# A change to a kernel

A Trainium2 kernel in raw Bass. Each change is traced through the code before it is run; then its result is given, and at the end why.

## The inputs

From the reference program:

~~~python
D_MODEL = 1024
BATCH = 1
SEQ = 256
DEPTH = 2
CTX_LEN = 256
GRID_W = 64
N_DIR = 2
N_BRANCH = 3
BRANCH_WIDTH = 512
RMS_EPS = 1e-6
NEG_INF = -1e30
RWKV_HEAD = 64
RWKV_HEADS = BRANCH_WIDTH // RWKV_HEAD
RWKV_DECAY_LORA = 64
RWKV_A_LORA = 64
RWKV_V_LORA = 32
RWKV_G_LORA = 128
RWKV_LNX_EPS = 64e-5
NA_HEAD = 64
NA_HEADS = BRANCH_WIDTH // NA_HEAD
NA_WIN_R = 8
NA_WIN_C = 16
NA_QC = 16
NA_BAND = NA_QC + NA_WIN_C
NA_NCB = GRID_W // NA_QC
MLSTM_HEADS = 4
MLSTM_DQK = 64
MLSTM_DV = BRANCH_WIDTH // MLSTM_HEADS
MLSTM_CHUNK = 64
GATE_CAP = 15.0
ROPE_ROT = MLSTM_DQK // 4
ROPE_BASE = 10000.0
N_EXPERTS = 64
TOP_K = 8
N_GROUPS = 8
TOPK_GROUPS = 4
D_EXPERT = 128
D_SHARED = 256
ROUTED_SCALE = 2.5
RWKV_COLS = 3 * BRANCH_WIDTH + N_DIR * RWKV_DECAY_LORA + N_DIR * RWKV_A_LORA + RWKV_G_LORA
NA_COLS = 3 * BRANCH_WIDTH
MLSTM_QK = MLSTM_HEADS * MLSTM_DQK
MLSTM_COLS = 2 * MLSTM_QK + 2 * BRANCH_WIDTH + 2 * N_DIR * MLSTM_HEADS
GATE_COLS = N_BRANCH * D_MODEL
~~~

The reference program's inputs, by name, type and shape:

~~~text
x: float32 [1, 256, 1024]
c: float32 [1, 1024]
ctx: float32 [1, 256, 1024]
c_ctx: float32 [1024]
w_ada: float32 [2, 1024, 6144]
b_ada: float32 [2, 6144]
norm1_g: float32 [2, 1024]
norm2_g: float32 [2, 1024]
w_in: float32 [2, 1024, 8080]
rw_mu: float32 [2, 1920]
rw_w0: float32 [2, 2, 512]
rw_w2: float32 [2, 2, 64, 512]
rw_a0: float32 [2, 2, 512]
rw_a2: float32 [2, 2, 64, 512]
rw_k_k: float32 [2, 512]
rw_k_a: float32 [2, 512]
rw_r_k: float32 [2, 8, 64]
rw_g2: float32 [2, 128, 512]
rw_lnx_g: float32 [2, 512]
rw_lnx_b: float32 [2, 512]
rw_v0: float32 [1, 512]
rw_v1: float32 [1, 512, 32]
rw_v2: float32 [1, 32, 512]
na_qn_g: float32 [2, 64]
na_kn_g: float32 [2, 64]
na_rpb: float32 [2, 8, 15, 31]
ml_i_bias: float32 [2, 2, 4]
ml_f_bias: float32 [2, 2, 4]
ml_norm_g: float32 [2, 512]
w_branch: float32 [2, 3, 512, 1024]
w_out: float32 [2, 1024, 1024]
moe_router: float32 [2, 1024, 64]
moe_bias: float32 [2, 64]
moe_w_gate: float32 [2, 64, 1024, 128]
moe_w_up: float32 [2, 64, 1024, 128]
moe_w_down: float32 [2, 64, 128, 1024]
sh_w_gate: float32 [2, 1024, 256]
sh_w_up: float32 [2, 1024, 256]
sh_w_down: float32 [2, 256, 1024]
~~~

## The kernel

This version passes the check below. Parts that the changes do not touch are left out, as marked.

~~~python
from contextlib import ExitStack
import numpy as np
import concourse.bass as bass
from concourse import mybir
F32 = mybir.dt.float32
U32 = mybir.dt.uint32
ALU = mybir.AluOpType
ACT = mybir.ActivationFunctionType
AX = mybir.AxisListType
P = 128
D = 1024
KD = D // P
SEQ = 256
CTX = 256
T = CTX + SEQ
DEPTH = 2
C = 512
KC = C // P
GRID_W = 64
HD = 64
HEADS = C // HD
L = 64
# ... lines 23 to 26 left out
E_ROUTED = 64
# ... lines 28 to 45 left out
R_T, K_T, V_T, WD_T, AD_T, GD_T, GATE_T = 0, 4, 8, 12, 13, 14, 15
NQ_T, NK_T, MQ_T, MK_T, MO_T = 0, 4, 8, 10, 12
PAR = {}
def _par_layout():
    at = 0
# ... lines 51 to 59 left out
    at = 0
# ... lines 61 to 69 left out
def constants():
    c = np.zeros((P, NCST), np.float32)
    def put(name, a):
        at, n = CST[name]
# ... lines 74 to 82 left out
    inv = (np.float32(10000.0) ** (-np.arange(16, dtype=np.float32) / np.float32(16))).astype(np.float32)
# ... lines 84 to 117 left out
    def __init__(self, sem, base=0):
        self.sem = sem
        self.base = base
    def at(self, n):
        return self.base + n
# ... lines 123 to 142 left out
    def cst(self, name, rows=P):
        at, n = CST[name]
        return self.cst_sb[0:rows, at:at + n]
    def par(self, l, name, rows=P):
        at, n = PAR[name]
# ... lines 148 to 153 left out
    at, g = {2: (1, "n1"), 3: (1, "n1"), 8: (4, "n2"), 9: (4, "n2")}[b]
    for s in range(2):
        last = dve.scalar_tensor_tensor(
            out=k.mod[:, l, s, b * 4:(b + 1) * 4], in0=k.mod[:, l, s, b * 4:(b + 1) * 4], scalar=1.0,
            in1=k.par(l, g)[:, b * 4 - at * KD:(b + 1) * 4 - at * KD], op0=ALU.add, op1=ALU.mult)
# ... lines 159 to 176 left out
        last = pe.matmul(out, k.gate_ring[:, v % k.slots, c], h[:, c], start=c == 0, stop=c == KD - 1)
    if c1 == KD:
        last.then_inc(k.ahead_done.sem, 1)
def gate_out(act, k, v, src):
    act.wait_ge(k.ahead_done.sem, k.ahead_done.at(v + 1))
    act.activation(k.gates[:, v], src, ACT.Copy).then_inc(k.ahead_out.sem, 1)
# ... lines 183 to 190 left out
def stage_start(nc, k, x, h, pr):
# ... lines 192 to 197 left out
    with ExitStack() as ctx:
        tmp = ctx.enter_context(nc.sbuf_tensor("start_tmp", [P, KD, T], F32))
# ... lines 200 to 205 left out
        ps = ctx.enter_context(nc.psum_tensor("mod_ps", [P, 2, 512], F32))
# ... lines 207 to 209 left out
        with nc.Block(no_gpsimd_drain=True) as block:
# ... lines 211 to 222 left out
            def _(act):
# ... lines 224 to 230 left out
                for j in range(ADA_FIRST):
                    act.wait_ge(block_done.sem, block_done.at(j + 1))
                    if j >= 2:
                        act.wait_ge(turned.sem, turned.at(j - 1))
                    act.activation(row[:, j % 2], ps[:, j % 2, 0:P], ACT.Copy).then_inc(row_out.sem, 1)
# ... lines 236 to 241 left out
            def _(pe):
# ... lines 243 to 249 left out
                def turn(j):
                    pe.wait_ge(row_out.sem, row_out.at(j + 1))
                    pe.transpose(psT[:, j, 0:P], row[:, j % 2], k.cst("ident")).then_inc(turned.sem, 1)
# ... lines 253 to 263 left out
            def _(dve):
# ... lines 265 to 272 left out
                for b in range(ADA_FIRST):
                    dve.wait_ge(turned.sem, turned.at(b + 1))
# ... lines 275 to 307 left out
def stage_norm(nc, k, l, x, h, t0, rt, xg, more_xg, sw):
# ... lines 309 to 314 left out
    M = len(segments) * E_ROUTED
    psScore, psBias = rt.bank[:, 1, 0:N], rt.bank[:, 0, 0:1]
    BY_DVE = 2
    with ExitStack() as ctx:
        tmp = ctx.enter_context(nc.sbuf_tensor(f"norm_tmp{l}", [P, KD, T], F32))
# ... lines 320 to 322 left out
        ps = ctx.enter_context(nc.psum_tensor(f"norm_ps{l}", [P, 512], F32))
        def parts(c):
            for s in range(2):
                if s * CTX >= t0:
                    cols = slice(s * CTX, (s + 1) * CTX)
                    yield (h[:, c, cols], tmp[:, c, cols], k.mod[:, l, s, 4 * KD + c:4 * KD + c + 1],
                           k.mod[:, l, s, 3 * KD + c:3 * KD + c + 1])
        with nc.Block(no_gpsimd_drain=True) as block:
            @block.sync
            def _(sp):
# ... lines 333 to 336 left out
                sp.dma_start(xg[:, 1:], xg[:, 0:1].broadcast_to([P, ROWS_AHEAD[l] - 3, D])).then_inc(k.cleared.sem, 16)
                sp.dma_start(more_xg, xg[:, 0:1].broadcast_to([P, 2, D])).then_inc(k.cleared.sem, 16)
# ... lines 339 to 364 left out
            def _(dve):
# ... lines 366 to 393 left out
                for j, half in enumerate(halves):
                    cols = slice(j * CTX, (j + 1) * CTX)
# ... lines 396 to 435 left out
def stage_projection(nc, k, l, h, pr, pn, vna, vml):
# ... lines 437 to 460 left out
        before = units[:len(pair_of)]
# ... lines 462 to 473 left out
    with ExitStack() as ctx:
        def sb(name, shape):
            return ctx.enter_context(nc.sbuf_tensor(f"win_{name}{l}", shape, F32))
        ps = ctx.enter_context(nc.psum_tensor(f"win_ps{l}", [P, NB, 512], F32))
        if NA:
            psA = ctx.enter_context(nc.psum_tensor(f"win_psA{l}", [P, 512], F32))
# ... lines 480 to 516 left out
        with nc.Block(no_gpsimd_drain=True) as block:
            @block.sync
            def _(sp):
                def load_ada(a):
                    if a >= 2:
                        sp.wait_ge(ada_summed.sem, ada_summed.at(a - 1))
                    src = k.d_ada[ada[a][0], ada[a][1]].rearrange("p (k n) -> p k n", k=KD)
                    for i in range(2):
                        sp.dma_start(halves[a % 2][i], src[:, i * HK:(i + 1) * HK]).then_inc(ada_in[a % 2].sem, 16)
# ... lines 526 to 589 left out
            def _(act):
                def row_out(a):
# ... lines 592 to 594 left out
                    act.activation(row[:, a % 2], psA[:, 0:P], ACT.Copy).then_inc(ada_out.sem, 1)
                for u, (pair, j, m) in enumerate(units):
                    q, n = first_done[u], 4 * j + m
                    act.wait_ge(done.sem, done.at(q + 1))
                    if pair:
                        if pair_of[u] >= 2:
                            act.wait_ge(taken.sem, taken.at(pair_of[u] - 1))
                        act.activation(p1[:, pair_of[u] % 2], ps[:, q % NB, 0:256], ACT.Copy).then_inc(act_out.sem, 1)
# ... lines 603 to 609 left out
            def _(dve):
# ... lines 611 to 659 left out
                if NA:
# ... lines 661 to 663 left out
                    dve.memset(psA[:], 0.0).then_inc(zeroed.sem, 1)
                else:
                    token_sums()
                for u, (pair, j, m) in enumerate(units):
                    p, q, n = pair_of[u], first_done[u], 4 * j + m
                    if pair:
                        own, one = tmp[:, p % 2], p1[:, p % 2]
# ... lines 671 to 681 left out
                        dve.tensor_tensor(own[:, 0], product("p6"), one, ALU.add).then_inc(dve_out.sem, 1)
                        dve.drain()
                        dve.memset(k.scratch[:, 0:1], 0.0).then_inc(taken.sem, 1)
                        dve.tensor_tensor(own[:, 1], product("p7"), own[:, 0], ALU.add).then_inc(dve_out.sem, 1)
# ... lines 686 to 715 left out
def stage_attention(nc, k, l, pn, vna, h1):
# ... lines 717 to 719 left out
    NU = len(units)
# ... lines 721 to 731 left out
    with ExitStack() as ctx:
# ... lines 733 to 756 left out
        with nc.Block(no_gpsimd_drain=True) as block:
# ... lines 758 to 772 left out
            def _(act):
                for i in range(NP):
                    act.activation(ksq[:, i], pn[:, NK_T + i], ACT.Square).then_inc(sq_done.sem, 1)
# ... lines 776 to 793 left out
                def turned_out(v):
                    for e in range(2):
# ... lines 796 to 799 left out
                        act.activation(pt[:, e, 0:n], psT[:, e, 0:n], ACT.Copy).then_inc(pt_out.sem, 1)
# ... lines 801 to 942 left out
def stage_mlstm(nc, k, l, pr, pn, vml, h1):
# ... lines 944 to 954 left out
    with ExitStack() as ctx:
# ... lines 956 to 981 left out
        psA = pp("psA", [P, 3, 512])
# ... lines 983 to 999 left out
        def sources(j, d):
            own = range(2) if j < 2 else range(2, 4)
            return [i for i in range(2) if j >= 2] + [i for i in own if (i <= j if d == 0 else i >= j)]
        with nc.Block(no_gpsimd_drain=True) as block:
# ... lines 1004 to 1022 left out
            def _(act):
# ... lines 1024 to 1047 left out
                for u, (h, d) in enumerate(units):
                    row = d * 4 + h
                    def diagonal(i):
                        act.wait_ge(arg_done.sem, arg_done.at(u + 1))
                        n, cols = w_at(i, i)
                        return act.activation(w[:, d, n, cols], arg[:, d, i * P:(i + 1) * P], ACT.Exp,
                                              bias=gT[:, i, row:row + 1])
                    def full(i, j):
                        n, cols = w_at(i, j)
# ... lines 1057 to 1061 left out
                    act.activation(bs[:, d, c0:T], psB[:, c0:T], ACT.Copy).then_inc(bs_done.sem, 1)
# ... lines 1063 to 1086 left out
            def _(dve):
# ... lines 1088 to 1114 left out
                def argue(u):
                    h, d = units[u]
                    dve.wait_ge(bs_done.sem, bs_done.at(u + 1))
                    dve.tensor_tensor(arg[:, d, c0:T].rearrange("p (j n) -> p j n", n=P),
                                      bs[:, d, c0:T].rearrange("p (j n) -> p j n", n=P),
                                      tri[:, d].unsqueeze(1).broadcast_to([P, NQ, P]), ALU.add).then_inc(arg_done.sem, 1)
# ... lines 1121 to 1173 left out
            def _(pe):
# ... lines 1175 to 1187 left out
                for i in range(6):
                    src = g[:, i * P:(i + 1) * P] if i < 4 else gc[:, (i - 4) * P:(i - 3) * P]
                    last = pe.transpose(psN[:, 0, i * 8:(i + 1) * 8], src, k.cst("ident", 8)[:, 0:8])
# ... lines 1191 to 1198 left out
                def scores(h):
# ... lines 1200 to 1203 left out
                    for i in range(2):
                        pe.matmul(psA[:, i, c0:T], pn[r:r + HD, kt, i * P:(i + 1) * P], pn[r:r + HD, qt, c0:T],
                                  start=True, stop=True)
                    for i in range(2):
                        last = pe.matmul(psA[:, 2, i * SEQ:(i + 1) * SEQ],
                                         pn[r:r + HD, kt, CTX + i * P:CTX + (i + 1) * P], pn[r:r + HD, qt, CTX:T],
                                         start=True, stop=True)
                    last.then_inc(qk_done.sem, 1)
                def mix(u):
# ... lines 1213 to 1215 left out
                    for j in TILES:
                        pe.wait_ge(pw_done.sem, pw_done.at(NG * u + (2 if j < 2 else NG)))
                        own = sources(j, d)
                        for i in own:
                            n, cols = w_at(i, j)
                            last = pe.matmul(num[:, j // 2, j % 2], pw[:, d, n, cols], vml[:, i, h],
                                             start=i == own[0], stop=i == own[-1])
# ... lines 1223 to 1247 left out
def stage_rwkv_features(nc, k, l, pr, pn, sg, aa, kk, ka, g, h):
# ... lines 1249 to 1272 left out
    with ExitStack() as ctx:
        def sb(name, shape):
            return ctx.enter_context(nc.sbuf_tensor(f"rf_{name}{l}", shape, F32))
# ... lines 1276 to 1279 left out
        reset = pn[:, NK_T + 2:NK_T + 4].rearrange("p a t -> p (a t)")[:, 0:T // L * (L + 1)].rearrange(
# ... lines 1281 to 1288 left out
        ps = ctx.enter_context(nc.psum_tensor(f"rf_ps{l}", [P, 4, 512], F32))
# ... lines 1290 to 1298 left out
        with nc.Block(no_gpsimd_drain=True) as block:
# ... lines 1300 to 1320 left out
            def _(act):
                def own(i):
# ... lines 1323 to 1326 left out
                def job(n):
# ... lines 1328 to 1333 left out
                    elif kind == "a":
                        last = act.activation(aa[:, d, c], ps[:, n % 4], ACT.Sigmoid,
                                              bias=k.par(l, "a0")[:, d * KC + c:d * KC + c + 1])
                    elif kind == "v1":
                        last = act.activation(low[:], ps[0:32, n % 4], ACT.Copy)
# ... lines 1339 to 1342 left out
                for i in range(4):
                    own(i)
# ... lines 1345 to 1347 left out
                for i in range(4, FIRST):
                    own(i)
                at = FIRST
                for n in range(G):
                    if n % 2 and at < NT:
                        own(at)
# ... lines 1354 to 1458 left out
            def _(pe):
# ... lines 1460 to 1473 left out
                for n, (kind, d, c) in enumerate(jobs):
# ... lines 1475 to 1481 left out
                    elif n >= 4 and d == 0:
                        pe.wait_ge(lora_out.sem, lora_out.at(n - 2))
                    o = ps[:, n % 4]
                    if kind in "wa":
                        src, wt = (pr[:, WD_T], w2) if kind == "w" else (pr[:, AD_T], a2)
                        r = d * HD
                        last = pe.matmul(o, wt[r:r + HD, c * P:(c + 1) * P], src[r:r + HD], start=True, stop=True)
                    elif kind == "g":
                        last = pe.matmul(o[:, first(GD_T):T], g2[:, c * P:(c + 1) * P], pr[:, GD_T, first(GD_T):T],
                                         start=True, stop=True)
                    elif kind == "v1":
# ... lines 1493 to 1496 left out
                        if c == 0:
                            pe.wait_ge(lora_out.sem, lora_out.at(n))
                        last = pe.matmul(o, v2[:, c * P:(c + 1) * P], low[:], start=True, stop=True)
                    last.then_inc(lora_done.sem, 1)
                    fill(BEFORE * KD + sum(map(pieces, range(n))), pieces(n))
        for x, n in zip((w_in, mix_done, sum_done, own_done, shifted, act_done, lora_done, lora_out, vf_moved, kk_raw,
                         ksq_done, ksum_done, kclamped, klogged, kroot_done, kk_done, ka_done, saved),
                        (16, 1, NT, NT, NT, 2, len(jobs), G, 16, KC, KC, KC, KC, KC, KC, KC, KC, 32)):
# ... lines 1505 to 1514 stand in the diff
    NST = T // L
    NV = T // P
    late = l == DEPTH - 1
    outs = range(NCH if late else 0, NST)
    with ExitStack() as ctx:
        def sb(name, shape):
            return [ctx.enter_context(nc.sbuf_tensor(f"sc_{name}{l}{d}", shape, F32)) for d in range(2)]
        bb = sb("bb", [P, KC, L])
        kd = sb("kd", [P, KC, L])
        S2 = sb("S2", [P, KC, L])
        rise = sb("rise", [P, KC, L])
        fall = [sb(f"fall{b}", [P, KC, L + 1]) for b in range(3)]
        ra = [sb("ra", [P, KC, 2, L]),
              [pn[:, NK_T + d].rearrange("p (c a n) -> p c a n", c=KC, a=2) for d in range(2)]]
        hat = [sb(f"hat{b}", [P, KC, 2, L]) for b in range(2)]
        room = h[:].rearrange("p c t -> p (c t)").rearrange("p (b d o c n) -> p b d o c n", b=2, d=2, o=2, c=KC)
# ... lines 1531 to 1536 stand in the diff
        rhs = sb("rhsb", [P, KC, L])
        S = sb("S", [P, KC, L])
        ps = [ctx.enter_context(nc.psum_tensor(f"sc_ps{l}{d}", [P, 4, 512], F32)) for d in range(2)]
        def half(d, bank, i):
            return ps[d][:, bank, i * 256:(i + 1) * 256].rearrange("p (c n) -> p c n", c=KC)
        psA = [ps[d][:, 0:2].rearrange("p b (h n) -> p b h n", n=P) for d in range(2)]
        psW = [half(d, 0, 0) for d in range(2)]
        psWT = [half(d, 1, 0) for d in range(2)]
        psA2 = [[half(d, 2, 1)[o * HD:(o + 1) * HD] for o in range(2)] for d in range(2)]
# ... lines 1546 to 1548 left out
        psR = [half(d, 3, 0) for d in range(2)]
# ... lines 1550 to 1552 left out
        def chunk(d, n):
            seg, i = n // NCH, n % NCH
            return seg * NCH + (i if d == 0 else NCH - 1 - i)
        def columns(d, n):
            return slice(chunk(d, n) * L, (chunk(d, n) + 1) * L)
        def w(eng, d, name, n, count=1):
            s = sem[d][name]
            eng.wait_ge(s.sem, s.at(count + (n - (outs.start if name == "rows" else 0)) * per_step[name]))
        def y_read(n):
            return 1 + len(range(outs.start, max(n, outs.start)))
        eye = k.cst("eye").unsqueeze(1).broadcast_to([P, KC, L])
        with nc.Block(no_gpsimd_drain=True) as block:
            @block.scalar
            def _(act):
                def exponentials(d, n):
                    if n:
                        w(act, d, "feats", n - 1)
                        w(act, d, "queries", n - 1)
                    sums = sg[:, d, :, chunk(d, n)]
                    act.activation(rise[d][:], sums[:, :, 1 - d:1 - d + L], ACT.Exp, scale=DECAY)
                    act.activation(fall[n % 3][d][:], sums, ACT.Exp, scale=-DECAY).then_inc(sem[d]["exps"].sem, 1)
                def values(j):
                    act.wait_ge(values_ps.sem, values_ps.at(j + 1))
                    src = psV[j % 2]
                    for i, r in ((0, 0), (1, HD)):
                        at = uv[:, 2 * j + i]
                        last = act.activation(at[HD:P].rearrange("p h n -> p (h n)"), src[r:r + HD], ACT.Copy)
                    last.then_inc(values_out.sem, 1)
                def copied(d, n, m):
                    w(act, d, "nn", n, m + 1)
                    act.activation(NT[d][:], psWT[d], ACT.Copy).then_inc(sem[d]["wtout"].sem, 1)
                def token_major(d, n):
                    w(act, d, "turned", n)
                    act.activation(bk[d][:].rearrange("p h n -> p (h n)"), psBK[d], ACT.Copy).then_inc(sem[d]["tok"].sem, 1)
# ... lines 1587 to 1596 stand in the diff
                                right_side(d, n)
                            if m == 4:
                                token_major(d, n)
                    if n + 2 < NST:
                        exponentials(0, n + 2)
                    for d in range(2):
                        at = uv[:, chunk(d, n)]
# ... lines 1604 to 1609 stand in the diff
                        if n in outs:
                            w(act, d, "rows", n)
                            act.activation(y[:, d, :, chunk(d, n), 0:L], psY[d], ACT.Copy
                                           ).then_inc(sem[d]["yout"].sem, 1)
                        if n + 1 < NST:
                            copied(d, n + 1, 0)
                for d in range(2):
# ... lines 1617 to 1622 stand in the diff
                    step(n)
                act.wait_ge(bonus_done.sem, bonus_done.at(1))
            def operands(eng, d, n):
                col = columns(d, n)
                w(eng, d, "exps", n)
                eng.tensor_tensor(bb[d][:], kk[:, :, col], aa[:, d, :, col], ALU.mult)
                eng.tensor_tensor(kd[d][:], ka[:, :, col], aa[:, d, :, col], ALU.mult)
                eng.drain()
                eng.tensor_tensor(kd[d][:], kd[d][:], pr[:, K_T:K_T + KC, col], ALU.add)
                eng.drain()
                if n > 1:
                    w(eng, d, "turned", n - 2)
                eng.tensor_tensor(hat[n % 2][d][:, :, 0], bb[d][:], rise[d][:], ALU.mult)
                eng.tensor_tensor(hat[n % 2][d][:, :, 1], kd[d][:], rise[d][:], ALU.mult
                                  ).then_inc(sem[d]["feats"].sem, 1)
            @block.gpsimd
            def _(pool):
                for b in range(2):
# ... lines 1641 to 1651 stand in the diff
                    f = j // NCH * NCH + max(j % NCH, NCH - 1 - j % NCH)
                    for d in range(2):
                        w(pool, d, "queries", f)
                    col = slice(j * L, (j + 1) * L)
                    both, key = aa[:, 0, :, col], pr[:, K_T:K_T + KC, col]
                    pool.tensor_tensor(both, both, aa[:, 1, :, col], ALU.add)
                    pool.drain()
                    pool.tensor_tensor(both, both, ka[:, :, col], ALU.mult)
# ... lines 1660 to 1664 left out
                    pool.tensor_tensor(both, both, k.par(l, "rk").unsqueeze(2).broadcast_to([P, KC, L]), ALU.mult)
# ... lines 1666 to 1668 left out
                for n in range(1, NST):
# ... lines 1670 to 1677 left out
            def _(dve):
                for d in range(2):
                    dve.memset(S[d][:], 0.0).then_inc(sem[d]["state"].sem, 1)
                    dve.memset(k.scratch[:, d:d + 1], 0.0).then_inc(sem[d]["yout"].sem, 1)
                dve.drain()
                def level_mask(d, m):
                    lev = k.cst(f"lev{d}").rearrange("p (m n) -> p m n", m=6)[:, m]
                    return lev.unsqueeze(1).broadcast_to([P, KC, L])
                def rows_query(d, n):
                    w(dve, d, "exps", n)
                    dve.tensor_tensor(ra[n % 2][d][:, :, 0], pr[:, R_T:R_T + KC, columns(d, n)], fall[n % 3][d][:, :, 1 - d:1 - d + L],
                                      ALU.mult)
                def key_query(d, n):
                    dve.scalar_tensor_tensor(out=ra[n % 2][d][:, :, 1], in0=kk[:, :, columns(d, n)], scalar=-1.0,
                                             in1=fall[n % 3][d][:, :, d:d + L], op0=ALU.mult, op1=ALU.mult
                                             ).then_inc(sem[d]["queries"].sem, 1)
                def first_factor(d, n):
                    w(dve, d, "mats", n)
                    for o in range(2):
                        last = dve.copy_predicated(X0[d][:, o:HEADS:2], level_mask(d, 0)[o * HD:(o + 1) * HD].bitcast(U32), psA2[d][o])
                    last.then_inc(sem[d]["xi"].sem, 1)
                def factor(d, n, m):
                    w(dve, d, "nn", n, m)
                    dve.tensor_tensor(XI[d][:], psW[d], level_mask(d, m), ALU.mult).then_inc(sem[d]["xi"].sem, 1)
                def inverse(d, n):
                    w(dve, d, "nn", n, 6)
                    dve.tensor_tensor(NT[d][:].rearrange("p (b c) n -> p b c n", b=2), psI[d],
                                      eye.rearrange("p (b c) n -> p b c n", b=2), ALU.add).then_inc(sem[d]["inv"].sem, 1)
                def masks(d, n):
# ... lines 1707 to 1715 stand in the diff
                    dve.tensor_tensor(S2[d][:], S[d][:], psS[d], ALU.add)
                def decay(d, n):
                    if n in outs:
                        w(dve, d, "rows", n)
                    dve.tensor_tensor(S[d][:], S2[d][:], fall[n % 3][d][:, :, L - d * L].unsqueeze(2).broadcast_to([P, KC, L]),
                                      ALU.mult).then_inc(sem[d]["state"].sem, 1)
                def step(n):
                    for m in range(1, 5):
                        for d in range(2):
                            factor(d, n, m + 1)
                        if n + 1 < NST:
# ... lines 1727 to 1729 left out
                    if n + 1 < NST:
# ... lines 1731 to 1734 left out
                    if n + 1 < NST:
# ... lines 1736 to 1746 left out
                dve.wait_ge(filled.sem, filled.at(1))
# ... lines 1748 to 1752 left out
                for n in range(NST):
                    step(n)
            @block.tensor
            def _(pe):
                heads = [(h, h // 2, (h % 2) * HD) for h in range(HEADS)]
                def values(j):
                    if j >= 2:
                        pe.wait_ge(values_out.sem, values_out.at(j - 1))
# ... lines 1761 to 1763 left out
                def matrices(d, n):
                    w(pe, d, "queries", n)
                    w(pe, d, "feats", n)
                    if n:
                        w(pe, d, "inv", n - 1)
                        w(pe, d, "rout", n - 1)
                    for h, hp, r in heads:
                        pe.matmul(psA[d][:, h % 2, hp], hat[n % 2][d][r:r + HD, hp].rearrange("p a n -> p (a n)"),
                                  ra[n % 2][d][r:r + HD, hp].rearrange("p a n -> p (a n)"), start=True, stop=True)
                    if n:
                        w(pe, d, "tok", n - 1)
                    for h, hp, r in heads:
                        last = pe.matmul(psA2[d][h % 2][:, hp], ra[n % 2][d][r:r + HD, hp, 1], hat[n % 2][d][r:r + HD, hp, 0],
                                         start=True, stop=True)
                    last.then_inc(sem[d]["mats"].sem, 1)
                def level(d, n, m):
                    w(pe, d, "xi", n, m + 1)
                    if m:
                        w(pe, d, "wtout", n, m)
                    else:
                        w(pe, d, "masked", n)
                    def place(hp, r, m):
# ... lines 1786 to 1792 stand in the diff
                        for r in (0, HD):
                            to, wt, x = operands_of(hp, r)
                            pe.matmul(psW[d][to:to + HD, hp], wt, x, start=True, stop=True)
                    def backward(hp, out):
                        for r in (0, HD):
                            to, wt, x = operands_of(hp, r)
                            last = pe.matmul(out[to:to + HD], x, wt, start=True, stop=True)
                        return last
                    if m < 5:
# ... lines 1802 to 1804 left out
                        if m:
                            last.then_inc(sem[d]["across"].sem, 1)
                        between(d, n, m)
                        if m:
                            w(pe, d, "across", n, m)
                        for hp in range(KC // 2):
                            forward(hp + KC // 2)
                            last = backward(hp, psWT[d][:, hp])
                    else:
                        for hp in range(KC // 2):
                            for b in range(2):
                                last = backward(hp + b * KC // 2, psI[d][:, b, hp])
                    last.then_inc(sem[d]["nn"].sem, 1)
                def between(d, n, m):
# ... lines 1819 to 1834 stand in the diff
                            last = pe.transpose(psBK[d][:, hp * P:(hp + 1) * P],
                                                hat[n % 2][d][:, hp].rearrange("p a n -> p (a n)"), k.cst("ident"))
                        last.then_inc(sem[d]["turned"].sem, 1)
                def corrections(d, n):
                    w(pe, d, "rout", n)
                    w(pe, d, "inv", n)
                    for h, hp, r in heads:
                        last = pe.matmul(psU[d][r:r + HD, hp], NT[d][r:r + HD, hp], rhs[d][r:r + HD, hp],
                                         start=True, stop=True)
                    last.then_inc(sem[d]["u"].sem, 1)
                def state_product(d, n):
                    w(pe, d, "uout", n)
                    if n + 1 == NST:
                        return
                    w(pe, d, "xi", n + 1)
                    for h, hp, r in heads:
                        last = pe.matmul(psS[d][r:r + HD, hp], bk[d][:, h], uv[:, chunk(d, n), h], start=True, stop=True)
                    last.then_inc(sem[d]["s"].sem, 1)
                def rows_of_chunk(d, n):
                    if n in outs:
                        for h, hp, r in heads:
                            pe.matmul(psY[d][r:r + HD, hp], uv[:, chunk(d, n), h], M[n % 2][d][:, h % 2, hp, 0:L],
                                      start=hp == 0, stop=False)
                def rows_of_state(d, n):
                    if n in outs:
                        for h, hp, r in heads:
                            last = pe.matmul(psY[d][r:r + HD, hp], S[d][r:r + HD, hp], ra[n % 2][d][r:r + HD, hp, 0],
                                             start=False, stop=hp == KC - 1)
                        last.then_inc(sem[d]["rows"].sem, 1)
                def step(n):
# ... lines 1865 to 1867 left out
                    if n + 1 < NST:
# ... lines 1869 to 1875 left out
                    for d in range(2):
                        if n + 1 < NST:
# ... lines 1878 to 1880 left out
                for j in range(NV):
                    values(j)
                pe.wait_ge(values_out.sem, values_out.at(NV))
# ... lines 1884 to 1887 left out
                for n in range(NST):
                    step(n)
        for d in range(2):
            for n in names:
                if n == "yout":
                    sem[d][n].advance(y_read(NST))
                elif n == "rows":
                    sem[d][n].advance(len(outs))
                elif n == "s":
                    sem[d][n].advance(NST - 1)
                else:
                    sem[d][n].advance(per_step[n] * NST)
        bonus_done.advance(1)
        values_ps.advance(NV)
        values_out.advance(NV)
        filled.advance(2)
def stage_rwkv_readout(nc, k, l, pr, bonus, g, y, h, late_gates):
# ... lines 1905 to 1909 left out
    def rows(d, c):
# ... lines 1911 to 1913 left out
    with ExitStack() as ctx:
# ... lines 1915 to 1920 left out
        psV = ctx.enter_context(nc.psum_tensor(f"ro_psV{l}", [P, KC, 512], F32))
        psB = ctx.enter_context(nc.psum_tensor(f"ro_psB{l}", [P, 2, 512], F32))
        with nc.Block(no_gpsimd_drain=True) as block:
# ... lines 1924 to 1929 left out
            def _(dve):
                for c in range(KC):
                    dve.tensor_tensor(rows(0, c), rows(0, c), rows(1, c), ALU.add).then_inc(y_sum.sem, 1)
                for c in range(KC):
                    dve.wait_ge(mean_ps.sem, mean_ps.at(c + 1))
                    dve.scalar_tensor_tensor(out=rows(0, c), in0=blocks(psM[:, c % 2, 0:N]), scalar=-1.0 / HD,
                                             in1=rows(0, c), op0=ALU.mult, op1=ALU.add).then_inc(cen.sem, 1)
# ... lines 1937 to 1939 left out
                for c in range(KC):
                    dve.wait_ge(root_done.sem, root_done.at(c + 1))
                    dve.tensor_tensor(rows(0, c), rows(0, c), blocks(root[:, c]), ALU.mult).then_inc(scaled.sem, 1)
                for c in range(KC):
                    dve.wait_ge(affine.sem, affine.at(c + 1))
                    dve.drain()
                    dve.tensor_tensor(rows(0, c), rows(0, c), blocks(t1[:, c]), ALU.add)
                    dve.drain()
                    dve.tensor_tensor(blocks(pr[:, R_T + c, t0:T]), rows(0, c), blocks(g[:, c, t0:T]), ALU.mult
                                      ).then_inc(out_done.sem, 1)
            @block.scalar
            def _(act):
                for c in range(KC):
                    act.wait_ge(cen.sem, cen.at(c + 1))
                    act.activation(blocks(sq[:, c]), rows(0, c), ACT.Square).then_inc(sq_done.sem, 1)
# ... lines 1955 to 1961 left out
                for c in range(KC):
                    act.wait_ge(scaled.sem, scaled.at(c + 1))
                    act.activation(rows(0, c), rows(0, c), ACT.Identity, scale=k.par(l, "lg")[:, c:c + 1],
# ... lines 1965 to 1968 left out
            def _(pe):
# ... lines 1970 to 1976 left out
                for c in range(KC):
# ... lines 1978 to 1980 left out
                    pe.matmul(blocks(psM[:, c % 2, 0:N]), k.cst("blk"), rows(0, c), start=True, stop=True
# ... lines 1982 to 1995 left out
def merge_plan(blocks, m0):
# ... lines 1997 to 2011 left out
    last = (now + 3.0, ("end", 0, 0))
    on_pe = {at: [] for _, at in hooks + [last]}
    turned = []
    def announce(a, when):
        free = [x for x in hooks if x[0] >= when and (not turned or x[0] > turned[-1][0])] + [last]
# ... lines 2017 to 2020 left out
        turned.append(second)
    sections, now, i, ready, finished = [], 0.0, 0, {}, 0
    for v in range(2 * KD):
        m = v if v < KD else None
        room = ends[v + 1] - (1.5 if v < KD else 0.0) if v + 1 < 2 * KD else 1e6
        now = max(now, ends[v]) + (OWN if v < KD else 0.8)
        items = []
        while i < blocks * KD and now + PIECE <= room:
            needed = i % KD == KD - 1 and finished < i // KD
            if needed and turned[finished][0] + 0.5 > room:
                break
            if finished < len(turned) and (needed or turned[finished][0] + 0.5 <= now):
                now = max(now, turned[finished][0] + 0.5)
# ... lines 2034 to 2044 left out
def stage_merge(nc, k, l, pr, pn, x, h, late_gates, t0, x_source):
# ... lines 2046 to 2064 left out
    with ExitStack() as ctx:
# ... lines 2066 to 2082 left out
        branch = (lambda c: pr[:, R_T + c, t0:T], lambda c: pn[:, NQ_T + c, t0:T], lambda c: pn[:, MO_T + c, t0:T])
        with nc.Block(no_gpsimd_drain=True) as block:
# ... lines 2085 to 2109 left out
            def _(pool):
                for i in range(2 * NA):
# ... lines 2112 to 2114 left out
                    half = slice(i % 2 * HK, (i % 2 + 1) * HK)
# ... lines 2116 to 2183 left out
            def _(act):
                def rows_out(at):
                    for kind, a in on_pe[at]:
                        if kind == "modulate":
# ... lines 2188 to 2190 left out
                            act.activation(row[:, a % 2], mod_banks(a)[0][:, 0:P], ACT.Copy).then_inc(ada_out.sem, 1)
# ... lines 2192 to 2292 left out
def stage_moe(nc, k, l, x, t0, gj, ring, h, rt, xg, more_y):
# ... lines 2294 to 2296 left out
    NH, NP, NU, UNITS = expert_units(l)
# ... lines 2298 to 2308 left out
    (table, ht_late, rows_clear, waited, turned, xt_out, xg_done, xs_done, xa_done, flipped, flip_out, y_done, out0, out1, next_list,
     next_ps, next_out) = k.signals("xp_table", "ht_late", "xp_clear", "xp_waited", "xp_turned", "xp_xt", "xp_gu", "xp_sig", "xp_act", "xp_flip",
                          "xp_flip_out", "xp_y", "xp_out0", "xp_out1", "xp_next", "xp_next_ps", "xp_next_out", fresh=True)
    with ExitStack() as ctx:
        def sb(name, shape, dt=F32):
# ... lines 2314 to 2321 left out
        tok = sb("tok", [P, NU], U32)
# ... lines 2323 to 2391 left out
        with nc.Block(no_gpsimd_drain=True) as block:
# ... lines 2393 to 2419 left out
            def _(pool):
                pool.memset(k.scratch[:, 0:1], 0.0).then_inc(y_done.sem, NU)
                pool.memset(k.scratch[:, 1:2], 0.0).then_inc(turned.sem, AHEAD)
# ... lines 2423 to 2435 left out
                def gather(r, u):
                    pool.wait_ge(turned.sem, rows_free(r, u))
# ... lines 2438 to 2466 left out
            def _(pe):
# ... lines 2468 to 2539 left out
                with pe.Fori(0, R) as r:
                    def turn(u):
# ... lines 2542 to 2546 left out
                        last.then_inc(turned.sem, 1)
# ... lines 2548 to 2595 left out
            def _(act):
# ... lines 2597 to 2600 left out
                for tt in range(NTT):
                    for q in range(2):
# ... lines 2603 to 2605 left out
                        act.activation(ht[:, tt % 2, q * 4:q * 4 + 4], psH[:, q], ACT.Copy).then_inc(ht_out.sem, 1)
# ... lines 2607 to 2611 left out
                with act.Fori(0, R) as r:
                    def tokens_out(u):
                        act.wait_ge(turned.sem, n_at(r, u) + AHEAD + 1)
# ... lines 2615 to 2623 left out
                    def rows_out(u):
                        act.wait_ge(y_done.sem, n_at(r, u) + NU + 1)
                        act.wait_ge(stored[u % OUT].sem, out_free(r, u))
                        act.activation(y_rows[u % OUT][:, 0:512], psY[:, 0], ACT.Copy).then_inc(out0.sem, 1)
# ... lines 2628 to 2637 left out
            def _(dve):
# ... lines 2639 to 2712 left out
                dve.tensor_scalar(far[:], pos[:], float(NH), k.cst("upper")[:, 0:1], ALU.is_ge, ALU.mult)
                dve.tensor_scalar(inc[:], pos[:], float(NH), float(HALF), ALU.is_lt, ALU.mult)
                dve.drain()
                dve.tensor_scalar(lo[:], far[:], FAR, k.cst("upper")[:, 1:2], ALU.mult, ALU.add)
# ... lines 2717 to 2744 left out
                dve.tensor_scalar(tok[:], dst[:], 3, None, ALU.logical_shift_right).then_inc(table.sem, 1)
# ... lines 2746 to 2781 left out
                with dve.Fori(0, R) as r:
# ... lines 2783 to 2822 left out
                    dve.tensor_scalar(tok[:], nxt[:], 3, None, ALU.logical_shift_right).then_inc(table.sem, 1)
# ... lines 2824 to 2828 left out
def stage_combine(nc, k, l, x, t0, gj, h=None, pr=None):
    N = T - t0
    NTT = N // P
    SL, PER = 8, 2
# ... lines 2833 to 2838 left out
    diag_done, summed, mixed, turned, x_done, out_done = k.signals(
# ... lines 2840 to 2845 left out
    with ExitStack() as ctx:
        own = SL // 2 if norm else SL
        yg_own = ctx.enter_context(nc.sbuf_tensor(f"cb_yg{l}", [P, own, PER, D], F32))
        yg = [yg_own[:, j] for j in range(own)]
        if norm:
# ... lines 2851 to 2853 left out
            tmp = ctx.enter_context(nc.sbuf_tensor(f"cn_tmp{l}", [P, 2, KD, P], F32))
# ... lines 2855 to 2858 left out
        ps = ctx.enter_context(nc.psum_tensor(f"cb_ps{l}", [P, 2, KD, P], F32))
        d_y = k.d_y.rearrange("(t p g j) n -> t g p j n", p=P, g=NG, j=PER)
        with nc.Block(no_gpsimd_drain=True) as block:
# ... lines 2862 to 2912 left out
            def _(dve):
# ... lines 2914 to 2929 left out
                def residual(tt):
                    dve.wait_ge(turned.sem, turned.at(tt + 1))
                    s = (t0 + tt * P) // CTX
                    cols = slice(t0 + tt * P, t0 + (tt + 1) * P)
# ... lines 2934 to 2943 left out
                for tt in range(NTT):
                    for i, j in enumerate(BY_DVE):
# ... lines 2946 to 2949 left out
                        if i == 0:
                            if tt >= 2:
                                dve.wait_ge(turned.sem, turned.at(tt - 1))
# ... lines 2953 to 2972 left out
            def _(pe):
# ... lines 2974 to 2980 left out
                for tt in range(NTT):
# ... lines 2982 to 2995 left out
                    last.then_inc(turned.sem, 1)
# ... lines 2997 to 3008 left out
def hybrid_backbone_kernel(nc, d):
# ... lines 3010 to 3019 left out
    with ExitStack() as top:
        def keep(name, shape, dt=F32):
# ... lines 3022 to 3031 left out
        pn = keep("pn", [P, 16, T])
        x = pn[:, NK_T:NK_T + KD]
        gj = [keep(f"gj{l}", [P, (T if l < DEPTH - 1 else CTX) // P * TOP_K]) for l in range(DEPTH)]
        for l in range(DEPTH):
            t0 = 0 if l < DEPTH - 1 else CTX
            with ExitStack() as lay:
                pr = lay.enter_context(nc.sbuf_tensor(f"pr{l}", [P, 16, T], F32))
# ... lines 3039 to 3092 left out
    def wt(w, cols=None):
# ... lines 3094 to 3165 left out
~~~

## The check

Each version is built for the chip and then run in the instruction-level simulator with its race detector on. The run must end, and the outputs must be finite and agree with the reference within bounds. A version can fail by a data race, a semaphore race, a deadlock, NaN or inf, wrong values, a read of memory that it has not written, or a refusal by the build. The simulator fills memory that was never written with NaN and refuses most reads of bytes that still belong to an earlier tile. The race detector takes semaphore waits and drains, with what follows from them, as order. Queue order serves between TensorE's matmuls and transposes, except in the row-tile case below; on another engine it does not order a compute instruction's write after an earlier compute instruction's read, whatever the distance. It also counts as data races, when nothing orders them, two engines on one PSUM bank and 32-partition quadrant, reads included; two matmuls from different row tiles of one tiling mode into one bank and quadrant; and two Pool instructions in which different Q7 cores both read or both write the same 16 partitions, the cores being counted from each operand's start partition. A wait on an engine's compute instruction covers its earlier compute instructions. Most reads of SBUF or PSUM bytes last written under another tensor's name are refused, padding included.

## Change 1, to the kernel above

~~~diff
--- before.py
+++ after.py
@@ -1505,10 +1505,10 @@
             x.advance(n)
         end_ahead(k, NF)
 def stage_rwkv_scan(nc, k, l, pr, pn, sg, aa, kk, ka, y, h):
-    names = ("exps", "feats", "queries", "mats", "turned", "masked", "tok", "xi", "across", "nn", "wtout", "inv", "r",
+    names = ("exps", "feats", "queries", "mats", "turned", "masked", "tok", "xi", "across", "nn", "wtout", "inv", "keys", "olds", "r",
              "rout", "u", "uout", "s", "rows", "yout", "state")
     per_step = dict(exps=1, feats=1, queries=1, mats=1, turned=1, masked=1, tok=1, xi=6, across=4, nn=6, wtout=5, inv=1,
-                    r=1, rout=1, u=1, uout=1, s=1, rows=1, yout=1, state=1)
+                    keys=1, olds=1, r=1, rout=1, u=1, uout=1, s=1, rows=1, yout=1, state=1)
     sem = [dict(zip(names, k.signals(*[f"scan{d}_{n}" for n in names]))) for d in range(2)]
     bonus_done, values_ps, values_out, filled = k.signals("scan_bonus", "scan_values_ps", "scan_values_out", "scan_filled")
     NCH = SEQ // L
@@ -1531,6 +1531,7 @@
         M = [[room[:, b, d] for d in range(2)] for b in range(2)]
         NT = sb("NT", [P, KC, L])
         XI = sb("XI", [P, KC, L])
+        own = [pn[0:HD, NK_T + 4 + d].rearrange("p (h n) -> p h n", h=HEADS) for d in range(2)]
         X0 = [pn[0:HD, NK_T + 2 + d].rearrange("p (h n) -> p h n", h=HEADS) for d in range(2)]
         bk = sb("bk", [P, HEADS, L])
         uv = ctx.enter_context(nc.sbuf_tensor(f"sc_uv{l}", [P, NST, HEADS, L], F32))
@@ -1587,10 +1588,24 @@
                 def right_side(d, n):
                     w(act, d, "r", n)
                     act.activation(rhs[d][:], psR[d], ACT.Copy, scale=0.5).then_inc(sem[d]["rout"].sem, 1)
+                def query_keys(d, n):
+                    w(act, d, "queries", n)
+                    act.activation(M[n % 2][d][0:HD, 0, :, L:P], ra[n % 2][d][0:HD, :, 1], ACT.Copy)
+                    act.activation(M[n % 2][d][0:HD, 1, :, L:P], ra[n % 2][d][HD:P, :, 1], ACT.Copy).then_inc(sem[d]["keys"].sem, 1)
+                def old_state(d, n):
+                    for e in range(2):
+                        w(act, e, "state", n)
+                    at = uv[:, chunk(d, n)]
+                    act.activation(at[0:HD, 0:HEADS:2], S[d][0:HD], ACT.Copy)
+                    act.activation(at[0:HD, 1:HEADS:2], S[d][HD:P], ACT.Copy).then_inc(sem[d]["olds"].sem, 1)
                 def step(n):
                     for m in range(1, 5):
                         for d in range(2):
                             copied(d, n, m)
+                            if m == 1:
+                                old_state(d, n)
+                            if n + 1 < NST and m == 4 and d == 0:
+                                query_keys(0, n + 1)
                             if n == 0 and m == 1:
                                 exponentials(d, 1)
                             if m == 2:
@@ -1604,6 +1619,8 @@
                         w(act, d, "u", n)
                         act.activation(at[0:HD, 0:HEADS:2], psU[d][0:HD], ACT.Copy)
                         act.activation(at[0:HD, 1:HEADS:2], psU[d][HD:P], ACT.Copy).then_inc(sem[d]["uout"].sem, 1)
+                    if n + 1 < NST:
+                        query_keys(1, n + 1)
                     if n + 2 < NST:
                         exponentials(1, n + 2)
                     for d in range(2):
@@ -1617,6 +1634,8 @@
                     exponentials(d, 0)
                 for j in range(NV):
                     values(j)
+                for d in range(2):
+                    query_keys(d, 0)
                 for d in range(2):
                     copied(d, 0, 0)
                 for n in range(NST):
@@ -1641,11 +1660,8 @@
                     pool.memset(room[:, b], 0.0)
                     if b == 0:
                         for d in range(2):
-                            pool.tensor_copy(X0[d], k.cst("eye", HD).unsqueeze(1).broadcast_to([HD, HEADS, L]))
-                    pool.drain()
-                    for o in range(2):
-                        for d in range(2):
-                            pool.tensor_copy(room[0:HD, b, d, o, :, L:P], eye[0:HD])
+                            for to in (X0[d], own[d]):
+                                pool.tensor_copy(to, k.cst("eye", HD).unsqueeze(1).broadcast_to([HD, HEADS, L]))
                     pool.drain()
                     pool.memset(k.scratch[:, 2 + b:3 + b], 0.0).then_inc(filled.sem, 1)
                 def bonus(j):
@@ -1707,9 +1723,16 @@
                     if n < 2:
                         dve.wait_ge(filled.sem, filled.at(n + 1))
                     w(dve, d, "mats", n)
-                    kept = k.cst(f"mra{d}").unsqueeze(1).broadcast_to([P, KC, P]).bitcast(U32)
-                    for o in range(2):
-                        last = dve.copy_predicated(M[n % 2][d][:, o], kept, psA[d][:, o])
+                    kept = k.cst(f"mra{d}")
+                    src = psA[d].rearrange("p b h n -> p (b h) n")
+                    to = M[n % 2][d].rearrange("p o c n -> p (o c) n")
+                    def mask(rows, cols):
+                        part = kept[rows, cols]
+                        return part.unsqueeze(1).broadcast_to([part.shape[0], HEADS, L]).bitcast(U32)
+                    lower, upper, every = slice(0, HD), slice(HD, P), slice(0, P)
+                    dve.copy_predicated(own[d], mask(lower, slice(L, P)), src[lower, :, L:P])
+                    dve.copy_predicated(to[upper, :, L:P], mask(upper, slice(L, P)), src[upper, :, L:P])
+                    last = dve.copy_predicated(to[every, :, 0:L], mask(every, slice(0, L)), src[every, :, 0:L])
                     last.then_inc(sem[d]["masked"].sem, 1)
                 def add_products(d, n):
                     w(dve, d, "s", n)
@@ -1786,7 +1809,7 @@
                         return HD - r if hp >= KC // 2 and m % 2 else r
                     def operands_of(hp, r):
                         if m == 0:
-                            return place(hp, r, 1), M[n % 2][d][0:HD, r // HD, hp, L:P], X0[d][:, 2 * hp + r // HD]
+                            return place(hp, r, 1), own[d][:, r // HD * KC + hp], X0[d][:, 2 * hp + r // HD]
                         at = place(hp, r, m)
                         return place(hp, r, m + 1), NT[d][at:at + HD, hp], XI[d][at:at + HD, hp]
                     def forward(hp):
@@ -1819,16 +1842,15 @@
                     if m == 0:
                         if n:
                             rows_of_state(d, n - 1)
-                    elif m == 1:
-                        w(pe, d, "state", n)
+                    elif m == 2:
+                        if n == 0:
+                            pe.wait_ge(values_out.sem, values_out.at(NV))
+                        w(pe, d, "olds", n)
+                        w(pe, d, "keys", n)
                         pe.wait_ge(sem[d]["yout"].sem, sem[d]["yout"].at(y_read(n)))
                         for h, hp, r in heads:
-                            pe.matmul(psR[d][r:r + HD, hp], ra[n % 2][d][r:r + HD, hp, 1], S[d][r:r + HD, hp],
-                                      start=hp == 0, stop=False)
-                    elif m == 2:
-                        for h, hp, r in heads:
-                            last = pe.matmul(psR[d][r:r + HD, hp], M[n % 2][d][HD:P, h % 2, hp, L:P],
-                                             uv[HD:P, chunk(d, n), h], start=False, stop=hp == KC - 1)
+                            last = pe.matmul(psR[d][r:r + HD, hp], M[n % 2][d][:, h % 2, hp, L:P], uv[:, chunk(d, n), h],
+                                             start=True, stop=True)
                         last.then_inc(sem[d]["r"].sem, 1)
                     elif m == 3:
                         for hp in range(KC):
~~~

### Trace

1. The diff, in order.
- Semaphores `keys` and `olds` per direction, each with `per_step` 1.
- `own[d]` is a view of `pn[0:HD, NK_T+4+d]`, 8 heads by 64 columns, tiles 8 and 9 of `pn`.
- ACT gains `query_keys` (writes `M[n%2][d][0:HD, :, :, L:P]`) and `old_state` (writes `uv[0:HD, chunk]`).
- `step` calls them: `old_state` at m == 1, `query_keys(0, n+1)` at m == 4, `query_keys(1, n+1)` after the `uout` copies. `query_keys(d, 0)` is called before step 0.
- Pool puts the identity in `own` instead of in `room`, and one drain goes.
- `masks` becomes three predicated copies: into `own`, into M's upper rows at L:P, and into M's columns 0:L.
- `operands_of` at m == 0 reads `own`.
- `between` drops the `state` wait and both `psR` passes, for one K=128 matmul per head at m == 2.

2. Shapes. `own[d]` has 8*64 = 512 = T columns. `src` merges bank and pair into index b*4+hp, and `operands_of` reads `r // HD * KC + hp`, the same index. `M[d]` is [P, 2, 4, 128], dense, so `(o c)` merges. Masks, PSUM sources and destinations start together at partition 0 or 64. The ACT copies between partition 64 and 0 have the form of the existing `psU[d][HD:P]` copy. These operands are legal.

3. Is the new `psR` value the same sum? For h = 2hp+o, M rows 0:63 hold `ra[o*HD.., hp, 1]` and uv rows 0:63 hold `S[o*HD.., hp]`; rows 64:127 hold the masked part and the values. One product over 128 rows equals the two old ones. `start=True` clears only written-bits; each output is complete in one matmul. The `psY` group opened by `rows_of_chunk(n-1)` closes in `between(d, n, 0)`, before m == 2. With K=128 there is only one row tile. The value agrees.

4. `own` has one buffer where M had two. Can `masks(d, n+1)` overwrite it while `level(d, n, 0)` reads it? `masks` waits `mats` n+1, and `matrices(n+1)` waits `inv` n, which follows `nn` 6 of n. PE's earlier level 0 is covered. Unmasked cells keep the identity, and the masked cells are the same every chunk. Whether tiles 8 and 9 of `pn` are free at this stage depends on the omitted stage order; nothing printed shows a use in the scan.

5. `old_state` overwrites `uv[0:HD, chunk]`, which the directions share. NCH = 4: chunk(0,1) = 1 and chunk(1,2) = 1, in adjacent steps. `old_state(1,2)` runs `for e in range(2): w(act, e, "state", n)`. State 2 of direction 0 comes from `decay(0,1)`, after `s` 1 and, where n is in outs, `rows` 1. Both PE readers of that chunk are therefore finished. For n = 0 the initial memset meets at(1); at n = 7, 1 + 7 decays meet 8.

6. Can `decay(d, n)` overwrite S during ACT's read? `add_products` waits `s` n; `state_product` waits `uout` n, an ACT instruction later than `old_state(d, n)`. The wait covers it. The later `u` copy over the same uv bytes waits `u`, which follows `rout`, `r` and PE's read. PE's dropped `state` wait is implied by `olds`, so `rows_of_state` stays ordered too.

7. Deadlock? `old_state(0, n)` also needs `state` of direction 1. The old PE code needed that before `nn` 2 of direction 1, and DVE issues `factor(0,n,2)` and `factor(1,n,2)` next to each other, so `decay(1, n-1)` stands before both. `query_keys(0, n+1)` needs `key_query(0, n+1)`, whose exact place is left out; even after `factor(1, n, 5)` it would need only ACT's `copied(1, n, 3)`, already issued. No cycle in the printed lines. Counts: `keys` 8 and `olds` 8 per direction equal per_step * NST.

8. Reuse of M by `query_keys(d, n+1)`: PE read M[(n+1)%2] at L:P for `r` n-1, and `right_side` made ACT wait for that. The read of `ra[n%2]` ends before PE's `keys` wait, so it precedes `nn` 3 of n, which DVE waits for before step n+1 starts. Both close.

9. First write of M's lower L:P cells. Pool runs `pool.memset(room[:, b], 0.0)` for b = 0 and 1 and then increments `filled`. `M[b][d]` is `room[:, b, d]`, so the memset covers exactly the bytes `query_keys` writes. DVE guards its own writes with `if n < 2: dve.wait_ge(filled.sem, filled.at(n + 1))`. `query_keys` has only `w(act, d, "queries", n)`. Does that wait carry the memset with it?

10. Take b = 1, `query_keys(0, 1)` in step 0 at m == 4. `queries` (0,1) comes from `key_query`, which waits nothing; `rows_query` waits `exps`, an ACT signal. DVE's printed waits up to there on `filled` reach count 1 only; the wait for 2 is in `masks(d, 1)`, after `mats` 1, which itself needs `queries` 1. ACT's other waits are `nn` up to 5 of chunk 0, `state` 0, `r` 0, `turned` 0, and `feats` 0 and `queries` 0 through `exponentials(d, 1)`.

11. Could Pool's later `feats` 1 reach ACT first? PE waits for it in `matrices(d, 1)`, which also waits `inv` 0, after `nn` 6 of chunk 0. `nn` 5 is earlier. ACT's `exponentials(0, 2)` waits `feats` 1, but comes after the m loop. Pool's printed operand loop is `for n in range(1, NST)`, so `feats` 0 appears to come from DVE, and carries no Pool work. No printed path leads from the second memset to `query_keys(0, 1)`.

12. For b = 0, `query_keys(d, 0)` needs `queries` (d, 0). Whether `key_query(d, 0)` stands before or after `dve.wait_ge(filled.sem, filled.at(1))` is left out. If before, the first memset is unordered as well, and a late memset would also erase the keys.

13. Weighing. Values, shapes, reuse of `own` and `uv`, and the semaphore counts hold. The fault is Pool's zero fill of `room[:, 1]` against ACT's copy into `M[1][0][0:HD, :, :, L:P]`: two writes on different engines with no wait between them. It does not depend on timing for a detector that counts only waits and drains. Only an unseen wait for the second fill could save it. The forecast is a data race.

Verdict before the run: it fails with a data race (chance of passing: 14 in 100).

### Result

The version failed with a data race.

~~~text
RaceCondition: Single-core race (core 0)
WRITE(h1_0) without proper synchronization with prior op WRITE(h1_0) which is Pool instruction #17, but this WRITE is only synchronized with Pool instructions through #16.
Prior Instruction I-4618 :  PL Memset out=[dt.float32@h1_0_set:[[4096, 128], [1, 2048]]] mode=Const constant=0 
Current Instruction I-4144 : ACT Activation wait:S[ml_root_85]>=2 out=[dt.float32@h1_0_set+64:[[4096, 64], [128, 4], [1, 64]]] in=[dt.float32@sc_ra00_set+64:[[512, 64], [128, 4], [1, 64]], 0, 1, 0] func=ActivationFunctionType.Copy 
~~~

## Trying a fix

Step 12 found it: offset 0, length 2048 is `room[:, 0]`, cleared by Pool #17; offset 64 from `sc_ra00` is `query_keys(0, 0)`, ordered only through #16. Steps 9–11 show the same slip for `room[:, 1]`. ACT must wait `filled` n + 1 when n < 2, in both directions.

~~~diff
--- before.py
+++ after.py
@@ -1590,4 +1590,6 @@
                     act.activation(rhs[d][:], psR[d], ACT.Copy, scale=0.5).then_inc(sem[d]["rout"].sem, 1)
                 def query_keys(d, n):
+                    if n < 2:
+                        act.wait_ge(filled.sem, filled.at(n + 1))
                     w(act, d, "queries", n)
                     act.activation(M[n % 2][d][0:HD, 0, :, L:P], ra[n % 2][d][0:HD, :, 1], ACT.Copy)
~~~

Each `filled` increment follows a Pool drain after that buffer's memset, so both first writes into M are ordered. Pool's printed fill loop has no wait, so the new wait should close no cycle, and `filled` still ends at 2. The remaining risk is a fault hidden behind the first: the left-out place of `key_query`, or another use of `pn` tiles 8 and 9. Passing is likely. Chance of passing: 80 in 100.

The patched version passed the check.

The pass confirms that ACT's wait on `filled` closes the reported race and that the check finds no second fault behind it; the patched version was not run on a chip. The patch cures the fault. For n = 0 the count also covers Pool's identity copies, so `query_keys(d, 0)` also waits for those. The wait for n = 1 was not tested alone. The forecast's remark on `key_query` rests on left-out lines.

## Why change 1 failed

The rule that decides the case is that engines are ordered only through semaphores; the Trainium skill's page "Trainium Architecture — The Big Picture" states it and calls unsynced concurrent access to the same memory a real hazard.

Before the change, Pool wrote the identity into these cells itself, with `pool.drain()` after the memset. DVE's `masks` waited for `filled`, and PE read after `masked`. The change moved the first write after the clear to ACT and took no such wait along.

On a chip a late memset could erase the keys; how often is not run.

The trace in hindsight. The forecast of a data race was right. Step 9 found the missing wait, and step 12 left open the pair that was reported, so "Step 12 found it" in the try says too much. Steps 10 and 13 put the race on `room[:, 1]`, while the message names the first fill. The b = 1 pair was never reported by a run. An unseen wait for the second fill, which step 13 names as the only rescue, would not have saved the version, since the race on the first fill would remain.

Step 5 is false where it counts two PE readers of the chunk: the new `psR` product reads `uv[:, chunk(d, n), h]` too. Its conclusion holds, since `s` 1 follows `uout` 1 and so `r` 1.

Step 9 is false in that the memset "covers exactly the bytes `query_keys` writes": it clears all of `room[:, b]`, which contains them.

Step 10 is false where it lists "`turned` 0" among ACT's waits before `query_keys(0, 1)`: `token_major` follows it in the m == 4 pass. Its list also leaves out `values_ps`, which ACT waits for in `values(j)` before step 0. It places the wait for `filled` 2 "after `mats` 1": within `masks` that wait stands before `w(dve, d, "mats", n)`, but `first_factor` has waited for `mats` 1 before it. The conclusion does not change, since `masks(0, 1)` cannot finish before `key_query(0, 1)` has been issued.

Steps 4, 7, 11 and 12 rested partly on left-out lines. The patched version leaves the reuse of `own`, `uv` and M unchanged, and the check raises nothing there.

To carry over. When a write into a buffer that another engine clears at the start moves to a new engine, check that the new writer is ordered after the clear of each slot, by its own wait or through a chain of waits that leads to it; a wait that only a later writer or reader holds does not cover it.
